# A change to a kernel

A Trainium2 kernel in raw Bass. Each change is traced through the code before it is run; then its result is given, and at the end why.

## The inputs

From the reference program:

~~~python
D_MODEL = 1024
BATCH = 1
SEQ = 512
DEPTH = 1
SSM_HEADS = 16
SSM_HEAD_DIM = 64
SSM_WIDTH = SSM_HEADS * SSM_HEAD_DIM
SSM_GROUPS = 2
SSM_STATE = 128
CONV_WIDTH = 4
CHUNK = 128
CONV_DIM = SSM_WIDTH + 2 * SSM_GROUPS * SSM_STATE
ATT_HEADS = 16
ATT_HEAD_DIM = 64
ATT_WIDTH = ATT_HEADS * ATT_HEAD_DIM
Q_BLOCK = 128
MIX_WIDTH = SSM_WIDTH + ATT_WIDTH
D_FF = 4 * D_MODEL
SPLITS = [SSM_WIDTH,
          SSM_WIDTH + CONV_DIM,
          SSM_WIDTH + CONV_DIM + SSM_HEADS,
          SSM_WIDTH + CONV_DIM + SSM_HEADS + ATT_WIDTH,
          SSM_WIDTH + CONV_DIM + SSM_HEADS + 2 * ATT_WIDTH,
          SSM_WIDTH + CONV_DIM + SSM_HEADS + 3 * ATT_WIDTH]
IN_COLS = SPLITS[-1] + ATT_HEADS
DEEPNORM_ALPHA = (2.0 * DEPTH) ** 0.25
DEEPNORM_BETA = (8.0 * DEPTH) ** -0.25
LN_EPS = 1e-5
RMS_EPS = 1e-5
CHUNK_2 = 64
N_PREV_CHUNKS = 8
BAND = N_PREV_CHUNKS + 1
D_MIX = D_MODEL
HEAD_DIM = 64
ATTN_WIDTH = D_MIX // 2
N_ATTN_HEADS = ATTN_WIDTH // HEAD_DIM
CONV_K = 3
def setup_inputs(seed=0):
    out = dict(first_inputs(seed))
    for name, value in second_inputs(seed + 1).items():
        if name != "x":
            out[name + "_2"] = value
    return out
def setup_inputs(seed=0):
    import zlib
    import numpy as np
    out = dict(_drawn_inputs(seed))
    spreads = {}
    factors = {'b_ada': 2.808,
     'conv_b': 8.0,
     'ssm_norm_w': 2.728,
     'ln1_b': 4.015,
     'ln2_b': 4.179,
     'q_norm_g_2': 8.0,
     'k_norm_g_2': 8.0,
     'rel_bias_2': 8.0}
    for name, (base, spread) in spreads.items():
        noise = np.random.default_rng([zlib.crc32(name.encode()), seed]).standard_normal(out[name].shape)
        drawn = base * np.exp(spread * noise) if base else spread * noise
        out[name] = __import__('jax').numpy.asarray(drawn.astype(out[name].dtype))
    for name, factor in factors.items():
        out[name] = (out[name] * factor).astype(out[name].dtype)
    return out
~~~

## The kernel

This version passes the check below. Parts that the changes do not touch are left out, as marked.

~~~python
from contextlib import ExitStack
import numpy as np
import concourse.bass as bass
from concourse import mybir
F32 = mybir.dt.float32
F32R = mybir.dt.float32r
ALU = mybir.AluOpType
ACT = mybir.ActivationFunctionType
AX = mybir.AxisListType.X
P = 128
S = 512
D = 1024
TB = S // P
KT = D // P
SSM_W, SSM_H, HD, ST = 1024, 16, 64, 128
# ... lines 16 to 28 left out
H2 = 8
CLIP = 128
NREL = 2 * CLIP + 1
SB = [(4, 384), (6, 0), (4, 0), (5, 0)]
# ... lines 33 to 61 left out
T_HID1 = 32
T_N2 = T_HID1 + 32
T_MIX = T_N2 + 8
T_N3 = T_MIX + 8
T_HID2 = T_N3 + 8
M_H, M_X1, M_HID1, M_N2, M_MIX, M_HID2 = 0, 8, 16, 48, 56, 60
R_H, R_SSM, R_ATT, R_X1, R_N2, R_ATT2, R_N3 = 0, 8, 16, 24, 32, 40, 44
ATT_BANKS = (6, 7, 2, 3, 6, 7, 4, 5)
XS_BANKS = (4, 5)
XBC_ORDER = (8, 9, 10, 11, 0, 1, 2, 3, 4, 5, 6, 7)
XS_ORDER = (8, 9, 0, 2, 4, 6, 1, 3, 5, 7)
SSM_BANKS = (0, 1, 2, 3, 4, 5, 0, 1)
# ... lines 74 to 79 stand in the diff
    def __init__(self, eng, sem):
        self.eng, self.sem, self.n, self.extra = eng, sem, 0, 0
    def __call__(self, ins):
        self.n += 1
        ins.then_inc(self.sem, 1)
        self.eng.wait_ge(self.sem, self.extra + self.n)
    def enter(self, i, per, first=0):
        self.start, self.per, self.extra = self.n, per, i * per - first * per
    def leave(self, times):
        assert self.n - self.start == self.per, (self.n - self.start, self.per)
        self.n, self.extra = self.start + times * self.per, 0
def build(nc, x, c, w_ada, b_ada, w_in, conv_w, conv_b, dt_bias, a_log, d_skip, ssm_norm_w, f_bias,
          attn_norm_w, w_out, ln1_g, ln1_b, w_ff_in, w_ff_out, ln2_g, ln2_b, norm1_g_2, w_in_2,
          q_norm_g_2, k_norm_g_2, rel_bias_2, conv_w_2, pool_w_2, pool_scale_2, w_out_2, norm2_g_2,
          w_mlp1_2, w_mlp2_2, out):
    with ExitStack() as ctx:
        def sb(name, shape, dt=F32):
            return ctx.enter_context(nc.sbuf_tensor(name, shape, dt))
        def sem(name):
            return ctx.enter_context(nc.semaphore(name))
        bank = [ctx.enter_context(nc.psum_tensor(f"bank{b}", [P, 512], F32)) for b in range(8)]
        raw = sb("raw", [P, 2, 2048])
        w_hi = sb("w_hi", [P, 2, 2048], F32R)
        w_lo = sb("w_lo", [P, 2, 2048], F32R)
# ... lines 104 to 107 left out
        for n in (1, 0):
            a_hi[n], a_lo[n] = sb(f"a_hi{n}", [P, KT, S], F32R), sb(f"a_lo{n}", [P, KT, S], F32R)
        tmp = sb("tmp", [P, 2, S])
        arena = sb("arena", [P, 22528])
        def view(at, *dims):
            n = int(np.prod(dims))
            v = arena[:, at:at + n]
            if len(dims) == 2:
                v = v.rearrange("p (a b) -> p a b", a=dims[0])
            elif len(dims) == 3:
                v = v.rearrange("p (a b c) -> p a b c", a=dims[0], b=dims[1])
            return v
        xtok = view(18432, TB, D)
        ada = view(0, 4, KT, 512)
        xbc = view(4096, CT, S)
        dtf = view(19456, 6, S)
        xs = view(10240, TB, D)
        btok = view(18432, TB, 2, ST)
        xc = view(19456, 1024)
        xd = view(20480, 1024)
        prev = view(21504, 1024)
        cbm = view(16384, 4, 2 * P)
        ada_late = [[view(18432 + 2048 * n, 2048) for n in range(2)], [view(10240 + 2048 * n, 2048) for n in range(2)]]
        off = view(5120, 1024)
        yacc = view(10240, TB, D)
        vtok = view(0, TB, D)
        att = view(4096, TB, D)
        ncb = view(8192, 2, S)
        ncm = view(9216, 2, S)
        qk = view(14336, 2, 4, S)
        prob = view(18432, 2, 1280)
        probT = view(20992, 1280)
        xre = view(0, TB, D)
        x1 = view(14336, TB, D)
        row = view(18432, 4, D)
        rl = view(0, 2, S)
        qkv2 = view(4096, 3, TB, 512)
        sq2 = view(0, TB, 512)
# ... lines 146 to 151 stand in the diff
        ident = sb("ident", [P, P])
        flip = sb("flip", [P, P])
        masks = sb("masks", [P, 2, P])
        keep = masks[:, 0]
        hide = masks[:, 1]
        poolw = masks
        ones = sb("ones", [P, P])
        vec_in = view(16384, 2, P)
        vec = sb("vec", [P, 2, P])
        cact = sb("cact", [P, KT])
        mod = sb("mod", [P, 80])
        col64 = sb("col64", [64, 4])
        dsk = sb("dsk", [P, SSM_H])
        dta = tmp[:, 0].rearrange("p (a b) -> p a b", a=8)
        ex2 = sb("ex", [P, 2, 3, SSM_H])
        st = sb("st", [P, 16])
        head_rs = sb("head_rs", [P, 64])
        st2 = sb("st2", [P, 64])
# ... lines 170 to 176 stand in the diff
        ext_d = nc.dram_tensor("ext_d", (H2, 512), F32).ap()
        v0, v1 = vec[:, 0, :], vec[:, 1, :]
        V_BADA, V_CONVW, V_CONVB, V_SSM = 0, 48, 96, 108
        V_ATT, V_N1, V_N2, V_CW2, V_PS, V_QG, V_KG, V_C = 0, 8, 16, 24, 30, 32, 33, 34
        V_LN = (42, 58)
        mxs, rsum, rinv = sb("mxs", [P, 2, 4]), sb("rsum", [P, 2, 4]), sb("rinv", [P, 2, 4])
        landed = [sem("landed0"), sem("landed1")]
        w_hi_made, w_lo_made, ticks = sem("w_hi_made"), sem("w_lo_made"), sem("ticks")
        evac = [sem("evac0"), sem("evac1")]
        even_done = sem("even_done")
        turned = sem("turned")
        tile_made, a_hi_made, a_lo_made = sem("tile_made"), sem("a_hi_made"), sem("a_lo_made")
        dve_link, act_link, pool_link = sem("dve_link"), sem("act_link"), sem("pool_link")
        cleared, consts = sem("cleared"), sem("consts")
        vecs_in, vecs_t, vecs_made, c_made = sem("vecs_in"), sem("vecs_t"), sem("vecs_made"), sem("c_made")
        x_in, small_in, mod_made = sem("x_in"), sem("small_in"), sem("mod_made")
        ada_in = [sem(f"ada_in{n}") for n in range(4)]
        late_in = [sem("late_in0"), sem("late_in1")]
        late_sum, col_mm, late_made = sem("late_sum"), sem("col_mm"), sem("late_made")
        ada_sum = sem("ada_sum")
        z_read, qk_read, yacc_read, yz_made = sem("z_read"), sem("qk_read"), sem("yacc_read"), sem("yz_made")
        dtf_abs, dtf_exp, a_col, scanned = sem("dtf_abs"), sem("dtf_exp"), sem("a_col"), sem("scanned")
        acs_out, cum_out, dta_t, dta_made = sem("acs_out"), sem("cum_out"), sem("dta_t"), sem("dta_made")
        tap_made, conv_act, xs_t, xs_made, cb_done, cb_evac = sem("tap_made"), sem("conv_act"), sem("xs_t"), sem("xs_made"), sem("cb_done"), sem("cb_evac")
        bc_in = [sem("bc_in0"), sem("bc_in1")]
        bc_sub, bc_exp, score_made = sem("bc_sub"), sem("bc_exp"), sem("score_made")
        ex_in, ex_made, xc_made, xd_made = sem("ex_in"), sem("ex_made"), sem("xc_made"), sem("xd_made")
        y_mm, st_mm, prev_made, y_made = sem("y_mm"), sem("st_mm"), sem("prev_made"), sem("y_made")
        y_sq, rs_made = sem("y_sq"), sem("rs_made")
        ncb_in = [sem("ncb_in0"), sem("ncb_in1")]
        ncm_made, s_mm, s_made, mx_made, p_made = sem("ncm_made"), sem("s_mm"), sem("s_made"), sem("mx_made"), sem("p_made")
        pt_t, pt_made, o_mm, o_made = sem("pt_t"), sem("pt_made"), sem("o_mm"), sem("o_made")
        rows_in, g_mm, g_made, xre_in, acc0 = sem("rows_in"), sem("g_mm"), sem("g_made"), sem("xre_in"), sem("acc0")
# ... lines 210 to 216 stand in the diff
        w_out_v = w_out[0].rearrange("(k p) n -> p k n", p=P)
        w_in2_v = w_in_2[0].rearrange("(k p) n -> p k n", p=P)
        w_out2_v = w_out_2[0].rearrange("(k p) n -> p k n", p=P)
        ff_v = [(w_ff_in[0].rearrange("(k p) n -> p k n", p=P), w_ff_out[0].rearrange("(k p) n -> p k n", p=P)),
                (w_mlp1_2[0].rearrange("(k p) n -> p k n", p=P), w_mlp2_2[0].rearrange("(k p) n -> p k n", p=P))]
        x_v = x[0].rearrange("(t p) d -> p t d", p=P)
        out_v = out[0].rearrange("(t p) d -> p t d", p=P)
        block = ctx.enter_context(nc.Block())
        def rows_of(vector, n):
            return vector.rearrange("a (k p) -> (a k) p", k=n)
        def at(i, per, const):
# ... lines 228 to 236 left out
        def _(sp):
            def load(i, per, u0, src, k, split=True):
                if split and not (isinstance(i, int) and i * per + u0 < 2):
                    sp.wait_ge(w_lo_made, at(i, per, u0 - 1))
                sp.dma_start(raw[:, u0 % 2].rearrange("p (k n) -> p k n", k=k), src).then_inc(landed[u0 % 2], 16)
            def columns(i, per, u0, w, col, split=True):
                load(i, per, u0, w[:, :, bass.ds(col, 256)], 8, split)
            def rows(i, per, u0, w, k, col, split=True):
                load(i, per, u0, w[:, bass.ds(k, 4), bass.ds(col, 512)], 4, split)
# ... lines 246 to 248 left out
            def late_ada(n):
                if n < 2:
                    sp.wait_ge(y_mm, 4)
                else:
                    sp.wait_ge(late_sum, n - 1)
                if n in (4, 5):
                    sp.wait_ge(y_sq, 4)
                    sp.wait_ge(turned, R_SSM + 8)
                col = 256 * (ADA_EARLY + n)
                sp.dma_start(late_slot(n).rearrange("p (k n) -> p k n", k=8), w_ada_v[:, :, col:col + 256])\
                    .then_inc(late_in[n % 2], 16)
            def ssd_row(ch):
                if ch >= 2:
                    sp.wait_ge(y_mm, ch - 1)
                else:
                    sp.wait_ge(acs_out, 16)
                sp.dma_start(bc[:, ch % 2], bass.AP(acs_d.tensor, ch * P, [[0, P], [S, 16], [1, P]]))\
                    .then_inc(bc_in[ch % 2], 16)
            def fox_row(h):
                if h >= 2:
                    sp.wait_ge(s_made, h - 1)
                sp.dma_start(ncb[:, h % 2], bass.AP(ncum_d.tensor, h * S, [[0, P], [1, S]]))\
                    .then_inc(ncb_in[h % 2], 16)
            def prelude():
                sp.wait_ge(cleared, 1)
                for at_, src, n, side in ((V_C, c, KT, 1), (V_BADA, b_ada, 48, 0), (V_CONVB, conv_b, CT, 0),
# ... lines 275 to 278 left out
                    sp.dma_start(vec_in[at_:at_ + n, side, :], src.rearrange("a (k p) -> (a k) p", k=n)).then_inc(vecs_in, 16)
                sp.dma_start(vec_in[V_CONVW:V_CONVW + 48, 0, :], conv_w[0].rearrange("i (k p) -> (i k) p", p=P)).then_inc(vecs_in, 16)
                sp.dma_start(vec_in[V_CW2:V_CW2 + 6, 1, :], conv_w_2[0].rearrange("i (k p) -> (i k) p", p=P)).then_inc(vecs_in, 16)
                for at_, src in ((V_QG, q_norm_g_2), (V_KG, k_norm_g_2)):
                    for half in range(2):
                        sp.dma_start(vec_in[at_:at_ + 1, 1, half * HD:half * HD + HD], src).then_inc(vecs_in, 16)
                sp.dma_start(xtok, x_v).then_inc(x_in, 16)
                for n in range(4):
                    sp.dma_start(ada[:, n], w_ada_v[:, :, n * 512:n * 512 + 512]).then_inc(ada_in[n], 16)
                sp.wait_ge(cleared, 3)
                unit = raw[:, 0].rearrange("p (k n) -> p k n", k=8)
                sp.dma_start(unit[:, :, 0:16], w_in_v[:, :, C_DT:C_DT + 16]).then_inc(landed[0], 16)
                sp.dma_start(unit[:, :, 32:48], w_in_v[:, :, C_F:C_F + 16]).then_inc(landed[0], 16)
                for dst, src in ((col64[0:16, 0:1], dt_bias), (col64[32:48, 0:1], f_bias), (col64[0:16, 2:3], a_log)):
                    sp.dma_start(dst, src.rearrange("a h -> h a")).then_inc(small_in, 16)
                sp.dma_start(dsk[:, :], bass.AP(d_skip.tensor, 0, [[0, P], [1, SSM_H]])).then_inc(small_in, 16)
            def feed_forward(u0, w1, w2):
                with sp.Fori(0, QUARTERS) as i:
# ... lines 297 to 302 left out
                columns(0, 0, U_XBC + b, w_in_v, C_XBC + P * XBC_ORDER[2 * b])
            ssd_row(0)
            ssd_row(1)
            four_rows(U_Z, w_in_v, 0, C_Z)
            ssd_row(2)
            ssd_row(3)
            for b, col in enumerate((C_Q, C_K)):
                columns(0, 0, U_QK + b, w_in_v, col)
            for half in range(2):
                for b in range(2):
                    rows(0, 0, U_V + 2 * half + b, w_in_v, 4 * b, C_V + 512 * half)
                late_ada(2 * half)
                late_ada(2 * half + 1)
            sp.wait_ge(cum_out, 16)
            sp.wait_ge(y_mm, 4)
            fox_row(0)
            fox_row(1)
            for b in range(2):
# ... lines 321 to 326 stand in the diff
                    u = U_QK1 + 2 + s // 2
                    if u < U_WO1:
                        columns(0, 0, u, w_in_v, (C_Q, C_K)[s // 2 % 2] + 256 * (2 + s // 4))
                    else:
                        n = u - U_WO1
                        rows(0, 0, u, w_out_v, 4 * (n % 2), 512 * (n // 2))
                if s < 10:
                    late_ada(6 + s)
            rows(0, 0, U_WO1 + 3, w_out_v, 4, 512)
            four_rows(U_WO2, w_out_v, KT, 0)
            feed_forward(U_FF1, *ff_v[0])
            four_rows(U_QKV2, w_in2_v, 0, 0)
# ... lines 339 to 345 left out
            sp.wait_ge(evac[0], 4 * (N_FF2[0] + 2 * QUARTERS))
            sp.dma_start(out_v[:, :, 0:512], x1[:, :, 0:512]).then_inc(out_sent, 16)
            for t in range(TB):
                sp.wait_ge(evac[1], 4 * (N_FF2[1] + 2 * QUARTERS - 1) + t + 1)
                sp.dma_start(out_v[:, t, 512:1024], x1[:, t, 512:1024]).then_inc(out_sent, 16)
            sp.wait_ge(out_sent, 16 * (TB + 1))
        @block.gpsimd
        def _(pool):
            link = Link(pool, pool_link)
            def constants():
# ... lines 356 to 358 left out
                for m in (ident[:], flip[:], hide):
                    link(pool.memset(m, 0.0))
                link(pool.memset(keep, 1.0))
                pool.memset(ones[:], 1.0).then_inc(consts, 1)
                pool.affine_select(out=ident[:], in_=ident[:], compare_op=ALU.not_equal, fill=1.0, base=0,
                                   pattern=[[-1, P]], channel_multiplier=1).then_inc(consts, 1)
                pool.affine_select(out=flip[:], in_=flip[:], compare_op=ALU.not_equal, fill=1.0, base=1 - P,
# ... lines 366 to 375 left out
            def inv_root(n, src, dst, scale, eps, signal, o=0):
                link(pool.tensor_scalar(st2[:, o:o + n], src, scale, eps, ALU.mult, ALU.add))
# ... lines 378 to 385 left out
            def lo(u0, i=0, per=0):
                pool.wait_ge(w_hi_made, at(i, per, u0 + 1))
                pool.tensor_tensor(w_lo[:, u0 % 2], raw[:, u0 % 2], w_hi[:, u0 % 2].bitcast(F32), ALU.subtract)\
                    .then_inc(w_lo_made, 1)
            def save_rows():
                pool.wait_ge(scanned, 5)
                pool.dma_start(acs_d, dtf[0:16, 1, :]).then_inc(acs_out, 16)
                pool.dma_start(ncum_d, dtf[32:48, 1, :]).then_inc(cum_out, 16)
            def fox_row(h):
                pool.wait_ge(ncb_in[h % 2], 16 * (h // 2 + 1))
                pool.tensor_tensor(ncm[:, h % 2].rearrange("p (i k) -> p i k", i=TB),
                                   ncb[:, h % 2].rearrange("p (i k) -> p i k", i=TB),
                                   hide.unsqueeze(1).broadcast_to([P, TB, P]), ALU.add).then_inc(ncm_made, 1)
# ... lines 399 to 408 stand in the diff
                    po = HD * (g % 2)
                    pool.dma_start(poolw[po:po + HD, g // 2, po:po + HD], pool_w_2[0, g]).then_inc(pool_in, 16)
            def relative_tiles():
                pool.wait_ge(ext_out, 32)
                pool.wait_ge(sum_made, 8)
# ... lines 414 to 420 stand in the diff
            pool.tensor_tensor(left(w_lo[:, 0]), left(raw[:, 0]), left(w_hi[:, 0].bitcast(F32)), ALU.subtract)\
                .then_inc(w_lo_made, 1)
            for u in range(U_XBC, U_XBC + 5):
                lo(u)
            save_rows()
            lo(U_XBC + 5)
            for u in range(U_Z, U_V + 4):
                lo(u)
            rms_root(0, RMS_EPS)
            lo(U_QK1)
            fox_row(0)
            fox_row(1)
# ... lines 433 to 481 left out
        def _(act):
            link = Link(act, act_link)
            def hi(u0, i=0, per=0, late=0):
# ... lines 485 to 488 left out
                act.activation(part(w_hi[:, u0 % 2]), part(raw[:, u0 % 2]), ACT.Copy).then_inc(w_hi_made, 1)
            def tile_hi(m0, buf, k):
                act.wait_ge(tile_made, m0 + 1)
                act.activation(a_hi[buf][:, k], tmp[:, m0 % 2], ACT.Copy).then_inc(a_hi_made, 1)
            def turned_hi(r0, buf, k, b, scale, bias=None):
                act.wait_ge(turned, r0 + k + 1)
                if bias is None:
                    act.activation(a_hi[buf][:, k], bank[b][:], ACT.Copy, scale=scale).then_inc(a_hi_made, 1)
                else:
                    act.activation(a_hi[buf][:, k], bank[b][:], ACT.Identity, scale=scale, bias=bias).then_inc(a_hi_made, 1)
            def read_rows(u0, s, dst, scale=None):
                for t in range(TB):
                    act.wait_ge(ticks, 2 * u0 + 3 + t // 2)
                    act.activation(dst(t), bank[4 * s + t][:], ACT.Copy, scale=scale(t) if scale else 1.0).then_inc(evac[s], 1)
# ... lines 503 to 515 left out
            def copy_probT(h, dst):
                if h:
                    act.wait_ge(o_mm, h)
                for m, (b, n) in enumerate(zip(PT_BANKS[h // 16], (4, 4, 2))):
                    act.wait_ge(pt_t, 3 * h + m + 1)
                    act.activation(dst[:, 512 * m:512 * m + n * P], bank[b][:, 0:n * P], ACT.Copy).then_inc(pt_made, 1)
# ... lines 522 to 535 left out
            def g_row(turn, b, place):
                for half in range(2):
                    act.wait_ge(g_mm, 2 * turn + half + 1)
                    act.activation(row[:, place, 512 * half:512 * half + 512], bank[b + half][:], ACT.Copy).then_inc(g_made, 1)
# ... lines 540 to 552 left out
            def copy_xs(m):
# ... lines 554 to 557 left out
                act.activation(dst, bank[XS_BANKS[m % 2]][:], ACT.Copy).then_inc(xs_made, 1)
# ... lines 559 to 607 left out
            def qk_tile(g, j, u, b):
                act.wait_ge(ticks, 2 * u + j + 1)
                act.activation(qk[:, g % 2, j], bank[b][:], ACT.Copy, scale=HD ** -0.5 if j < 2 else 1.0).then_inc(qk_read, 1)
# ... lines 611 to 623 left out
            squares(0, xs, view(16384, D), yz_made, lambda t: t + 1)
# ... lines 625 to 629 left out
            def wo1_tile(n):
# ... lines 631 to 634 left out
                t, half = n % 4, n // 4
                act.activation(yacc[:, t, 512 * half:512 * half + 512], bank[n % 2][:], ACT.Copy,
# ... lines 637 to 643 left out
                if s >= 2:
                    copy_probT(s - 2, probT)
                if s < 12:
                    if s % 2 == 0:
                        hi(U_QK1 + s // 2 + 1)
                    qk_tile(s // 4 + 1, s % 4, U_QK1 + 2 * (s // 4), s % 2)
                if 1 <= s < 17:
                    h = s - 1
                    probabilities(h, lambda q: prob[:, h % 2, QO[q]:QO[q] + (q + 1) * P], prob[:, h % 2])
                for n in WO1_TILES[s]:
                    wo1_tile(n)
# ... lines 655 to 660 stand in the diff
            act.wait_ge(ticks, 2 * U_WO1 + 8)
            for n in (6, 7):
                wo1_tile(n)
            for k in range(4, KT):
                turned_hi(R_ATT, 1, k, ATT_BANKS[k], v1[:, V_ATT + k:V_ATT + k + 1])
            hi(U_WO2 + 1)
            squares(1, att, tmp[:].rearrange("p a b -> p (a b)"), o_made, lambda t: 16)
            hi(U_WO2 + 2)
            hi(U_WO2 + 3)
            hi(U_WO2 + 4)
            for k in range(KT):
# ... lines 672 to 674 left out
            hi(U_QKV2 + 1)
            for k in range(KT):
                turned_hi(R_N2, 0, k, k, mod[:, 64 + k:65 + k], mod[:, 72 + k:73 + k])
            junk = view(10240, D)
            hi(U_QKV2 + 2)
            squares(2, x1, junk, ln_made, lambda t: 4 + t + 1)
            act.wait_ge(rs_made, 3)
            for n in range(3):
                if n:
                    hi(U_QKV2 + 2 * n + 1)
                    hi(U_QKV2 + 2 * n + 2)
                read_rows(U_QKV2 + 2 * n, n % 2, lambda t: qkv2[:, n, t], lambda t: st[:, 4 + t:5 + t])
# ... lines 687 to 692 stand in the diff
                    hi(U_CP + s // 2 + 2)
                if 1 <= s < 9:
                    def score(q):
                        b, o = SB[q]
                        return bank[b][:, o:o + (q + 1) * P]
                    probabilities(16 + s - 1, score, prob2[:, (s - 1) % 2])
                if s >= 2:
                    copy_probT(16 + s - 2, prob2T)
                if s == 6:
                    tile_hi(M_MIX, 1, 4)
                    tile_hi(M_MIX + 1, 1, 5)
# ... lines 704 to 717 left out
        def _(dve):
            link = Link(dve, dve_link)
            def tile_lo(t0, m0, buf, k, i=0, per=0):
                dve.wait_ge(a_hi_made, at(i, per, t0 + 1))
                dve.tensor_tensor(a_lo[buf][:, k], tmp[:, m0 % 2], a_hi[buf][:, k].bitcast(F32), ALU.subtract)\
# ... lines 723 to 726 left out
            def split_affine(t0, m0, buf, scale, bias):
                for k in range(KT):
                    dve.wait_ge(a_hi_made, t0 + k + 1)
                    tmp_free(t0 + k)
                    dve.tensor_scalar(tmp[:, k % 2], bank[k][:], scale(k), bias(k), ALU.mult, ALU.add).then_inc(tile_made, 1)
                    dve.wait_ge(tile_made, m0 + k + 1)
                    tile_lo(t0 + k, m0 + k, buf, k)
            def split_turned(t0, buf, scale, banks, k0=0):
                for k in range(len(banks)):
                    dve.wait_ge(a_hi_made, t0 + k + 1)
                    dve.scalar_tensor_tensor(a_lo[buf][:, k0 + k], bank[banks[k]][:], scale(k), a_hi[buf][:, k0 + k].bitcast(F32),
                                             ALU.mult, ALU.subtract).then_inc(a_lo_made, 1)
# ... lines 739 to 747 left out
            def output(h, dst):
# ... lines 749 to 753 left out
                dve.tensor_tensor(dst, bank[3][:, 256:512].rearrange("p (t d) -> p t d", t=TB),
                                  rinv[:, 1].unsqueeze(2).broadcast_to([P, TB, HD]), ALU.mult).then_inc(o_made, 1)
            def half_stats(t, half):
                ins = dve.bn_stats(stat[:, 2 * t + half], x1[:, t, 512 * half:512 * half + 512])
                if half:
                    link(ins)
                    dve.bn_aggr(mv[:, t], stat[:, 2 * t:2 * t + 2].rearrange("p a b -> p (a b)")).then_inc(ln_var, 1)
            def normalize(turn, t):
                dve.wait_ge(ln_rs, 4 * turn + t + 1)
                dve.tensor_scalar(x1[:, t], x1[:, t], mv[:, t, 0:1], st[:, 8 + t:9 + t], ALU.subtract, ALU.mult).then_inc(xhat_made, 1)
            def gain(turn):
                dve.wait_ge(turned, (R_X1, R_N2)[turn] + 8)
                dve.wait_ge(rows_in, 32 * turn + 32)
                for t in range(TB):
                    link(dve.tensor_tensor(x1[:, t], x1[:, t], row[:, 1], ALU.mult))
                    dve.tensor_tensor(x1[:, t], x1[:, t], row[:, 2], ALU.add).then_inc(ln_made, 1)
# ... lines 770 to 774 left out
            def feed_forward(u0, t0, m0, n0, p0, i, add):
# ... lines 776 to 783 left out
                for b in range(2):
                    for t in range(TB):
                        wait_row(u0 + 4 + 2 * b, p0 + b, t, i, 8, 2)
                        dve.wait_ge(evac[b], at(i, 8, 4 * (n0[b] + 1) + t))
                        add(b, t, slice(512 * b, 512 * b + 512))
            def weigh(acc, src, before, signal):
# ... lines 790 to 792 left out
                for k in range(1, KT):
                    ins = dve.scalar_tensor_tensor(acc, src(k), cact[:, k:k + 1], acc, ALU.mult, ALU.add)
# ... lines 795 to 801 left out
            def start():
# ... lines 803 to 810 left out
                link(dve.tensor_tensor(mod[:, 0:16], bank[7][:, 256:272], v0[:, V_BADA:V_BADA + 16], ALU.add))
                dve.tensor_scalar(mod[:, 8:16], mod[:, 8:16], 1.0, None, ALU.add).then_inc(mod_made, 1)
                split_affine(T_H, M_H, 0, lambda k: mod[:, 8 + k:9 + k], lambda k: mod[:, k:k + 1])
            def late_mod():
                link(dve.tensor_scalar(mod[:, 16:24], mod[:, 16:24], 1.0, None, ALU.add))
                link(dve.tensor_scalar(mod[:, 32:48], mod[:, 32:48], 1.0, None, ALU.add))
# ... lines 817 to 820 left out
                dve.tensor_tensor(mod[:, 56:64], mod[:, 56:64], mod[:, 24:32], ALU.add).then_inc(late_made, 1)
            def softplus(part):
                W = [dtf[0:64, n] for n in range(6)]
                if part == 0:
# ... lines 825 to 829 left out
                    dve.tensor_scalar(W[0], bank[0][0:64, :], col64[:, 0:1], col64[:, 1:2], ALU.add, ALU.mult).then_inc(evac[0], 4)
                    dve.wait_ge(evac[0], 4)
                    dve.scalar_tensor_tensor(W[1], W[0], -1.0, W[0], ALU.mult, ALU.max).then_inc(dtf_abs, 1)
                elif part == 1:
                    dve.wait_ge(dtf_exp, 1)
                    link(dve.tensor_scalar(W[3], W[2], 2.0, None, ALU.add))
# ... lines 836 to 839 left out
                    for n in range(17, 9, -2):
                        link(dve.scalar_tensor_tensor(W[5], W[5], 1.0 / n, W[4], ALU.add, ALU.mult))
                else:
                    for n in range(9, 1, -2):
                        link(dve.scalar_tensor_tensor(W[5], W[5], 1.0 / n, W[4], ALU.add, ALU.mult))
                    link(dve.scalar_tensor_tensor(W[5], W[5], 1.0, W[3], ALU.add, ALU.mult))
                    link(dve.tensor_scalar(W[0], W[0], 0.0, None, ALU.max))
                    link(dve.scalar_tensor_tensor(W[0], W[5], 2.0, W[0], ALU.mult, ALU.add))
                    link(dve.tensor_scalar(W[2], W[0], col64[:, 3:4], None, ALU.mult))
                    for ch in range(TB):
                        cols = slice(ch * P, ch * P + P)
                        dve.tensor_tensor_scan(dtf[0:16, 1, cols], ones[0:16, :], dtf[0:16, 2, cols], 0.0,
                                               ALU.mult, ALU.add).then_inc(scanned, 1)
                    dve.tensor_tensor_scan(dtf[32:48, 1, :], ones[32:48, 0:1].broadcast_to([16, S]), dtf[32:48, 2, :], 0.0,
                                           ALU.mult, ALU.add).then_inc(scanned, 1)
            def convolve(n):
                q = XBC_ORDER[n]
                dve.wait_ge(tap_made, n + 1)
                for lag in (1, 2, 3):
                    w = V_CONVW + (3 - lag) * CT + q
                    ins = dve.scalar_tensor_tensor(xbc[:, q, lag:], bank[n % 4][:, 0:S - lag], v0[:, w:w + 1],
                                                   xbc[:, q, lag:], ALU.mult, ALU.add)
# ... lines 862 to 867 left out
            def per_head(ap):
                return ap.unsqueeze(2).broadcast_to([P, SSM_H, HD])
# ... lines 870 to 873 left out
            def mask_cb():
                for b in range(2):
                    dve.wait_ge(cb_done, b + 1)
                    dve.tensor_tensor(cbm[:, 2 * b:2 * b + 2].rearrange("p a (g l) -> p (a g) l", g=2),
                                      bank[6 + b][:].rearrange("p (a l) -> p a l", a=4),
                                      keep.unsqueeze(1).broadcast_to([P, 4, P]), ALU.mult).then_inc(cb_evac, 1)
            def ssd():
                dve.wait_ge(cum_out, 16)
                def decay_in(ch):
# ... lines 883 to 886 left out
                    dve.tensor_tensor(ex2[:, ch % 2, 2], b[:, :, P - 1], acs, ALU.subtract).then_inc(ex_in, 1)
                    dve.wait_ge(ex_made, 3 * ch + 3)
                    link(dve.tensor_tensor(b, b, acs.unsqueeze(2).broadcast_to([P, SSM_H, P]), ALU.subtract))
# ... lines 890 to 902 left out
                for ch in range(TB):
# ... lines 904 to 906 left out
                    c4 = cbm[:, ch].rearrange("p (g l) -> p g l", g=2).unsqueeze(2).broadcast_to([P, 2, 8, P])
# ... lines 908 to 911 left out
                    if ch:
                        for g in range(2):
                            part = slice(512 * g, 512 * g + 512)
                            d = e[:, 0, 8 * g:8 * g + 8].unsqueeze(2).broadcast_to([P, 8, HD])
                            ins = dve.tensor_tensor(by_head(off[:, part]), by_head(bank[2 + g][:]), d, ALU.mult)
                        link(ins)
                        link(dve.tensor_tensor(yc, off, yc, ALU.add))
                    for g in range(2):
                        part = slice(512 * g, 512 * g + 512)
                        dve.tensor_tensor(yc[:, part], bank[g][:], yc[:, part], ALU.add).then_inc(y_made, 1)
                    if ch < TB - 1:
                        if ch:
                            link(dve.tensor_tensor(by_head(prev), by_head(prev), per_head(e[:, 1]), ALU.mult))
                        for g in range(2):
                            part = slice(512 * g, 512 * g + 512)
                            if ch:
                                dve.tensor_tensor(prev[:, part], bank[4 + g][:], prev[:, part], ALU.add).then_inc(prev_made, 1)
# ... lines 929 to 936 left out
            def fox_scores(h):
                dve.wait_ge(ncm_made, h + 1)
# ... lines 939 to 941 left out
                if h == 14:
                    dve.wait_ge(col_mm, 4 + N_LATE)
                    link(dve.tensor_tensor(mod[:, 16:48], bank[6][:, ADA_COL:ADA_COL + 32], v0[:, V_BADA + 16:V_BADA + 48], ALU.add))
                for q in range(TB):
                    b, o = SB[q]
                    dst = prob[:, h % 2, QO[q]:QO[q] + (q + 1) * P]
                    if q:
                        dve.tensor_tensor(dst[:, 0:q * P], bank[b][:, o:o + q * P], ncb[:, h % 2, 0:q * P], ALU.add)
                    ins = dve.tensor_tensor(dst[:, q * P:q * P + P], bank[b][:, o + q * P:o + q * P + P],
                                            ncm[:, h % 2, q * P:q * P + P], ALU.add)
# ... lines 952 to 955 left out
            def short_conv():
                for n in range(2):
# ... lines 958 to 961 left out
                    for lag in (1, 2):
                        w = v1[:, V_CW2 + 4 - 2 * lag + n:V_CW2 + 5 - 2 * lag + n]
                        link(dve.scalar_tensor_tensor(y[:, lag:], z[:, 0:S - lag], w, y[:, lag:], ALU.mult, ALU.add))
# ... lines 965 to 968 left out
            def pool_counts():
                cnt = pinv[:, 1]
                link(dve.tensor_tensor_scan(cnt, ones[:, 0:16], ones[:, 0:16], 0.0, ALU.mult, ALU.add))
# ... lines 972 to 974 left out
            def pooling(n):
                if n == 0:
                    pool_counts()
                for n in (n,):
                    u, m = cp[:, 6 + n], cp[:, 2 + n]
                    src, at_ = u, 0
                    for lag in (1, 2) if n == 0 else (1, 2, 4, 8):
                        dst = cp[:, at_]
                        link(dve.tensor_copy(dst[:, 0:lag], src[:, 0:lag]))
                        link(dve.tensor_tensor(dst[:, lag:], src[:, lag:], src[:, 0:S - lag], ALU.add))
                        src, at_ = dst, 1 - at_
                    for po, place, w in ((0, at_, 2 if n == 0 else 8), (64, 1 - at_, 4 if n == 0 else 16)):
                        h = slice(po, po + 64)
                        link(dve.tensor_tensor(m[h, 0:16], cp[h, place, 0:16], pinv[h, n], ALU.mult))
                        link(dve.tensor_tensor(m[h, 0:16], m[h, 0:16], u[h, 0:16], ALU.subtract))
                        ins = dve.scalar_tensor_tensor(m[h, 16:], cp[h, place, 16:], 1.0 / w, u[h, 16:], ALU.mult, ALU.subtract)
# ... lines 991 to 1002 left out
            def head_norm():
# ... lines 1004 to 1010 left out
                for n in range(2):
                    q = qkv2[:, n].rearrange("p t (h d) -> p (t h) d", d=HD)
                    dve.tensor_tensor(q, q, head_rs[:, 32 * n:32 * n + 32].unsqueeze(2).broadcast_to([P, 32, HD]), ALU.mult)\
# ... lines 1014 to 1046 left out
            for t in range(TB):
                link(dve.scalar_tensor_tensor(yacc[:, t], xre[:, t], ALPHA, yacc[:, t], ALU.mult, ALU.add))
            dve.wait_ge(rs_made, 2)
            dve.wait_ge(g_made, 2)
            for half in range(2):
                for t in range(TB):
                    part = slice(512 * half, 512 * half + 512)
                    wait_row(U_WO2 + 2 * half, P_WO2 + half, t)
                    dve.scalar_tensor_tensor(x1[:, t, part], bank[4 * half + t][:], st[:, 4 + t:5 + t], row[:, 0, part],
                                             ALU.mult, ALU.mult).then_inc(evac[half], 1)
                    dve.wait_ge(evac[half], 4 * N_WO2[half] + t + 1)
                    dve.tensor_tensor(x1[:, t, part], x1[:, t, part], yacc[:, t, part], ALU.add).then_inc(sum_made, 1)
                    dve.wait_ge(sum_made, 4 * half + t + 1)
                    half_stats(t, half)
                    if half and t:
# ... lines 1062 to 1066 left out
            def accumulate(b, t, part):
                dve.tensor_tensor(yacc[:, t, part], bank[4 * b + t][:], yacc[:, t, part], ALU.add).then_inc(evac[b], 1)
            def accumulate_last(b, t, part):
# ... lines 1070 to 1072 left out
                dve.scalar_tensor_tensor(x1[:, t, part], x1[:, t, part], ALPHA, yacc[:, t, part], ALU.mult, ALU.add).then_inc(sum_made, 1)
                dve.wait_ge(sum_made, 8 + 4 * b + t + 1)
                half_stats(t, b)
                if b and t:
                    normalize(1, t - 1)
            with dve.Fori(0, QUARTERS - 1) as i:
                feed_forward(U_FF1, T_HID1, M_HID1, N_FF1, P_FF1, i, accumulate)
            dve.wait_ge(g_made, 4)
            dve.wait_ge(ln_made, 4)
            feed_forward(U_FF1, T_HID1, M_HID1, N_FF1, P_FF1, QUARTERS - 1, accumulate_last)
            normalize(1, TB - 1)
            split_affine(T_N2, M_N2, 0, lambda k: mod[:, 64 + k:65 + k], lambda k: mod[:, 72 + k:73 + k])
            gain(1)
            head_norm()
            def read_cp(n):
# ... lines 1088 to 1093 stand in the diff
                    dve.wait_ge(q2_t, 4 * n + k + 1)
                    dve.tensor_scalar(qkT2[:, n, k], bank[3 + k][:], v1[:, V_QG + n:V_QG + n + 1],
                                      HD ** -0.5 if n == 0 else 1.0, ALU.mult, ALU.mult).then_inc(q2_made, 1)
                if n == 0:
                    read_cp(1)
            for s in range(10):
                if s < 6:
                    read_cp(2 + s)
                if s >= 2:
                    h = s - 2
# ... lines 1104 to 1109 stand in the diff
                elif s == 6:
                    pooling(0)
                    split_conv()
                elif s == 7:
                    pooling(1)
            split_pool()
            split_turned(T_MIX + 4, 1, lambda k: 1.0, range(4))
            for half in range(2):
                for t in range(TB):
                    part = x1[:, t, 512 * half:512 * half + 512]
                    wait_row(U_WO3 + 2 * half, P_WO3 + half, t)
                    dve.tensor_tensor(part, bank[4 * (1 - half) + t][:], part, ALU.add).then_inc(evac[1 - half], 1)
            split_turned(T_N3, 0, lambda k: v1[:, V_N2 + k:V_N2 + k + 1], N3_BANKS)
            def add_scaled(b, t, part):
                dve.scalar_tensor_tensor(x1[:, t, part], bank[4 * b + t][:], st[:, 12 + t:13 + t], x1[:, t, part],
                                         ALU.mult, ALU.add).then_inc(evac[b], 1)
# ... lines 1126 to 1129 left out
        def _(pe):
# ... lines 1131 to 1171 left out
            def turn_blocks(src, banks, ready, set_free):
                for half in range(2):
                    if half:
                        set_free()
                    for t in range(TB):
                        if half == 0:
                            ready(t)
                        for k in range(4 * half, 4 * half + 4):
# ... lines 1180 to 1201 left out
            def sum_columns(src, b, col, n, signal):
                for h in range(n):
                    last = pe.matmul(bank[b][:, col + h:col + h + 1], src[:, P * h:P * h + P], ones[:, 0:1], start=True, stop=True)
# ... lines 1205 to 1235 left out
            def g_row(col, b):
                for half in range(2):
                    for k in range(4):
                        m = col + 4 * half + k
                        last = pe.matmul(bank[b + half][:, k * P:k * P + P], mod[:, m:m + 1].broadcast_to([P, P]), ident[:],
# ... lines 1241 to 1365 left out
            for s in range(18):
# ... lines 1367 to 1376 left out
                if s < 16:
# ... lines 1378 to 1386 left out
                    q_, k_ = qk[po:po + HD, (s // 4) % 2, tile], qk[po:po + HD, (s // 4) % 2, 2 + tile]
                    for q in range(TB):
                        b, o = SB[q]
                        last = pe.matmul(bank[b][:, o:o + (q + 1) * P], q_[:, P * q:P * q + P], k_[:, 0:(q + 1) * P],
# ... lines 1391 to 1427 left out
            turn_blocks(x1, range(KT), norm_ready(1, N_QKV2), lambda: pe.wait_ge(evac[1], 4 * N_QKV2[1]))
            pe.wait_ge(a_lo_made, T_N2 + 4)
            row_pair(U_QKV2, 0, N_QKV2[0], 0, T_N2)
            row_pair(U_QKV2 + 2, 1, N_QKV2[1], 0)
            row_pair(U_QKV2 + 4, 0, N_QKV2[0] + 1, 0)
            pe.wait_ge(evac[1], 4 * N_WO3[1])
            for t in range(TB):
                last = pe.matmul(bank[4][:, P * t:P * t + P], st[:, 4 + t:5 + t].broadcast_to([P, P]), ident[:], start=True, stop=True)
            last.then_inc(rrow_mm, 1)
            pe.wait_ge(evac[0], 4 * N_WO3[0])
            def cp_tile(n):
                if n >= 2:
# ... lines 1440 to 1449 stand in the diff
                        last = pe.transpose(bank[3 + k][:, P * t:P * t + P], qkv2[:, n, t, P * k:P * k + P], ident[:])
                    last.then_inc(q2_t, 1)
# ... lines 1452 to 1458 stand in the diff
                if s < 6:
                    cp_tile(2 + s)
                if s >= 2:
                    h = s - 2
                    values(16 + h, prob2T, lambda k: qkv2[:, 2, k, h * HD:h * HD + HD])
                if s < 8:
                    if s:
                        pe.wait_ge(p_made, 4 * (16 + s))
                    po, tile = HD * (s % 2), s // 2
                    q_, k_ = qkT2[po:po + HD, 0, tile], qkT2[po:po + HD, 1, tile]
# ... lines 1469 to 1482 stand in the diff
                    pe.wait_ge(pool_in, 64)
                    for n in range(2):
                        pe.wait_ge(m_made, n + 1)
                        pe.matmul(bank[CP_BANKS[n]][:], poolw[:, n, :], cp[:, 2 + n], start=True, stop=True).then_inc(m_mm, 1)
            pe.wait_ge(p_made, 4 * 24)
            pe.wait_ge(tile_made, M_MIX + 4)
            row_half(U_WO3, 0, 1, 1, 4, True, False, lambda kk: T_MIX + kk - 3)
            pe.wait_ge(pt_made, 3 * 24)
            pe.wait_ge(o_made, 24)
            turn(att2, 4)
            row_half(U_WO3, 1, 1, 1, 0, False, True, lambda kk: T_MIX + 4 + kk + 1)
# ... lines 1494 to 1500 left out
_INS = ["x", "c", "w_ada", "b_ada", "w_in", "conv_w", "conv_b", "dt_bias", "a_log", "d_skip", "ssm_norm_w", "f_bias",
        "attn_norm_w", "w_out", "ln1_g", "ln1_b", "w_ff_in", "w_ff_out", "ln2_g", "ln2_b", "norm1_g_2", "w_in_2",
        "q_norm_g_2", "k_norm_g_2", "rel_bias_2", "conv_w_2", "pool_w_2", "pool_scale_2", "w_out_2", "norm2_g_2",
# ... lines 1504 to 1519 left out
~~~

## The check

Each version is built for the chip and then run in the instruction-level simulator with its race detector on. The run must end, and the outputs must be finite and agree with the reference within bounds. A version can fail by a data race, a semaphore race, a deadlock, NaN or inf, wrong values, a read of memory that it has not written, or a refusal by the build. The simulator fills memory that was never written with NaN and refuses most reads of bytes that still belong to an earlier tile. The race detector takes semaphore waits and drains, with what follows from them, as order. Queue order serves between TensorE's matmuls and transposes, except in the row-tile case below; on another engine it does not order a compute instruction's write after an earlier compute instruction's read, whatever the distance. It also counts as data races, when nothing orders them, two engines on one PSUM bank and 32-partition quadrant, reads included; two matmuls from different row tiles of one tiling mode into one bank and quadrant; and two Pool instructions in which different Q7 cores both read or both write the same 16 partitions, the cores being counted from each operand's start partition. A wait on an engine's compute instruction covers its earlier compute instructions. Most reads of SBUF or PSUM bytes last written under another tensor's name are refused, padding included.

## Change 1, to the kernel above

~~~diff
--- before.py
+++ after.py
@@ -74,6 +74,7 @@
 ADA_COL = 256
 PT_BANKS = ((7, 2, 3), (1, 2, 3))
 CP_BANKS = (0, 7)
+REL_BANKS = ((5, 6), (1, 2))
 N3_BANKS = (4, 5, 6, 7, 0, 1, 2, 3)
 WO1_TILES = ((),) * 12 + ((0,), (1,), (2,), (3,), (4, 5), ())
 class Link:
@@ -146,6 +147,7 @@
         qkT2 = view(10240, 2, 4, S)
         cp = view(18432, 8, S)
         relt = view(2048, 2, H2, P)
+        rel_row = view(22272, 256)
         prob2 = view(4096, 2, 1280)
         prob2T = view(6656, 1280)
         att2 = view(0, TB, 512)
@@ -170,7 +172,6 @@
         stat = sb("stat", [P, 8, 6])
         mv = sb("mv", [P, TB, 2])
         nhalf = sb("nhalf", [P, 64])
-        relc = sb("relc", [P, H2])
         pinv = sb("pinv", [P, 2, 16])
         acs_d = nc.dram_tensor("acs_d", (16, S), F32).ap()
         ncum_d = nc.dram_tensor("ncum_d", (16, S), F32).ap()
@@ -210,7 +211,9 @@
         cp_read, rrow_mm, rrow_made, r2_made, xhat_made = sem("cp_read"), sem("rrow_mm"), sem("rrow_made"), sem("r2_made"), sem("xhat_made")
         ln_var, ln_rs, ln_made, sum_made = sem("ln_var"), sem("ln_rs"), sem("ln_made"), sem("sum_made")
         qk_sq, qk_rs, qk_made, q2_t, q2_made = sem("qk_sq"), sem("qk_rs"), sem("qk_made"), sem("q2_t"), sem("q2_made")
+        rel_raw, ext_made = sem("rel_raw"), sem("ext_made")
         ext_out, rel_in, rel_made, pool_in = sem("ext_out"), sem("rel_in"), sem("rel_made"), sem("pool_in")
+        rel_flip, bias_made = sem("rel_flip"), sem("bias_made")
         m_made, m_mm, out_sent = sem("m_made"), sem("m_mm"), sem("out_sent")
         w_in_v = w_in[0].rearrange("(k p) n -> p k n", p=P)
         w_ada_v = w_ada[0].rearrange("(k p) n -> p k n", p=P)
@@ -321,6 +324,7 @@
                 columns(0, 0, U_QK1 + b, w_in_v, (C_Q, C_K)[b] + 256)
             late_ada(4)
             late_ada(5)
+            sp.dma_start(rel_row[0:H2], rel_bias_2[0][:, 1:NREL]).then_inc(rel_raw, 16)
             for s in range(14):
                 fox_row(s + 2)
                 if s % 2 == 0:
@@ -399,10 +403,15 @@
             def load_row(n, src):
                 pool.dma_start(row[:, n], bass.AP(src.tensor, 0, [[0, P], [1, D]])).then_inc(rows_in, 16)
             def relative():
-                rb = rel_bias_2.tensor
-                pool.dma_start(ext_d[:, 0:NREL], rel_bias_2[0]).then_inc(ext_out, 16)
-                pool.dma_start(ext_d[:, NREL:NREL + P].unsqueeze(2), bass.AP(rb, NREL - 1, [[NREL, H2], [0, P], [1, 1]]), allow_slow_non_contiguous=True).then_inc(ext_out, 16)
-                pool.dma_start(relc[0:1, :].unsqueeze(2), bass.AP(rb, NREL - 1, [[0, 1], [NREL, H2], [1, 1]]), allow_slow_non_contiguous=True).then_inc(rel_in, 16)
+                pool.wait_ge(rel_raw, 16)
+                pool.wait_ge(ncm_made, 5)
+                pool.memset(rel_row[32:32 + H2, 0:P], 0.0).then_inc(ext_made, 1)
+                pool.wait_ge(ext_made, 1)
+                link(pool.tensor_scalar(rel_row[0:H2, 0:255], rel_row[0:H2, 0:255], rel_row[0:H2, 255:256], None, ALU.subtract))
+                pool.memset(rel_row[0:H2, 255:256], 0.0).then_inc(ext_made, 1)
+                pool.wait_ge(ext_made, 2)
+                pool.dma_start(ext_d[:, 1:NREL], rel_row[0:H2, 0:256]).then_inc(ext_out, 16)
+                pool.dma_start(ext_d[:, NREL:NREL + P], rel_row[32:32 + H2, 0:P]).then_inc(ext_out, 16)
             def pool_weights():
                 link(pool.memset(poolw[:], 0.0))
                 for g in range(4):
@@ -414,7 +423,7 @@
                 for n in range(2):
                     pool.dma_start(relt[:, n], bass.AP(ext_d.tensor, 1 + CLIP * n, [[1, P], [512, H2], [1, P]]))\
                         .then_inc(rel_in, 16)
-                pool.wait_ge(rel_in, 48)
+                pool.wait_ge(rel_in, 32)
                 pool.memset(relt[0:64, 0, :, 0:64], NEG).then_inc(rel_made, 1)
             constants()
             pool.wait_ge(w_hi_made, 1)
@@ -655,6 +664,7 @@
             g_row(0, 4, 0)
             for k in range(4):
                 turned_hi(R_ATT, 1, k, ATT_BANKS[k], v1[:, V_ATT + k:V_ATT + k + 1])
+            act.wait_ge(ext_out, 32)
             g_row(1, 4, 3)
             act.wait_ge(ticks, 2 * U_WO1 + 7)
             hi(U_WO2)
@@ -687,6 +697,11 @@
             act.wait_ge(rrow_mm, 1)
             act.activation(tmp[:, 1], bank[4][:], ACT.Copy).then_inc(rrow_made, 1)
             hi(U_CP + 1)
+            act.wait_ge(rel_flip, 1)
+            for n in range(2):
+                for half in range(2):
+                    act.activation(relt[:, 1 - n, 4 * half:4 * half + 4].rearrange("p s k -> p (s k)"), bank[REL_BANKS[n][half]][:], ACT.Copy)\
+                        .then_inc(bias_made, 1)
             hi(U_CP + 2)
             for s in range(10):
                 if s in (2, 4):
@@ -1088,6 +1103,18 @@
                 dve.wait_ge(rrow_made, 1)
                 dve.wait_ge(ticks, 2 * U_CP + n + 1)
                 dve.tensor_tensor(cp[:, n], bank[CP_BANKS[n % 2]][:], tmp[:, 1], ALU.mult).then_inc(cp_read, 1)
+            def add_relative(s):
+                if s == 0:
+                    dve.wait_ge(bias_made, 4)
+                for q in range(TB):
+                    b, o = SB[q]
+                    n = (q + 1) * P
+                    if q == 0:
+                        dve.tensor_tensor(bank[b][:, o:o + P], bank[b][:, o:o + P], relt[:, 1, s], ALU.add)
+                    else:
+                        near = bank[b][:, o + n - 2 * P:o + n].rearrange("p (a k) -> p a k", a=2)
+                        last = dve.tensor_tensor(near, near, relt[:, :, s], ALU.add)
+                link(last)
             read_cp(0)
             for n in range(2):
                 for k in range(4):
@@ -1104,6 +1131,7 @@
                     output(16 + h, att2[:, :, h * HD:h * HD + HD])
                 if s < 8:
                     dve.wait_ge(s_mm, 16 + s + 1)
+                    add_relative(s)
                     maxima(16 + s, lambda q: bank[SB[q][0]][:, SB[q][1]:SB[q][1] + (q + 1) * P])
                 if s == 5:
                     short_conv()
@@ -1440,10 +1468,17 @@
                     pe.wait_ge(cp_read, n - 1)
                 column_tile(U_CP + n // 2, n % 2, 0, bank[CP_BANKS[n % 2]][:])
             cp_tile(0)
+            pe.wait_ge(rel_made, 1)
+            for n in range(2):
+                for s in range(H2):
+                    last = pe.matmul(bank[REL_BANKS[n][s // 4]][:, P * (s % 4):P * (s % 4) + P], relt[:, n, s, :], flip[:], start=True, stop=True)
+            last.then_inc(rel_flip, 1)
             pe.wait_ge(rrow_made, 1)
             for n in range(2):
                 pe.wait_ge(qk_made, n + 1)
                 for k in range(4):
+                    if n == 0 and k == 2:
+                        pe.wait_ge(bias_made, 2)
                     if n:
                         pe.wait_ge(q2_made, k + 1)
                     for t in range(TB):
@@ -1452,7 +1487,7 @@
                 if n == 0:
                     cp_tile(1)
             pe.wait_ge(q2_made, 8)
-            pe.wait_ge(rel_made, 1)
+            pe.wait_ge(bias_made, 4)
             for s in range(10):
                 if s >= 2:
                     probs_t(16 + s - 2, prob2[:, s % 2])
@@ -1469,14 +1504,7 @@
                     for q in range(TB):
                         b, o = SB[q]
                         n = (q + 1) * P
-                        pe.matmul(bank[b][:, o:o + n], q_[:, P * q:P * q + P], k_[:, 0:n], start=True, stop=False)
-                        if q >= 2:
-                            far = (q - 1) * P
-                            pe.matmul(bank[b][:, o:o + far], ones[0:1, 0:P], relc[0:1, s:s + 1].broadcast_to([1, far]),
-                                      start=False, stop=False)
-                        if q >= 1:
-                            pe.matmul(bank[b][:, o + n - 2 * P:o + n - P], relt[:, 1, s, :], flip[:], start=False, stop=False)
-                        last = pe.matmul(bank[b][:, o + n - P:o + n], relt[:, 0, s, :], flip[:], start=False, stop=True)
+                        last = pe.matmul(bank[b][:, o:o + n], q_[:, P * q:P * q + P], k_[:, 0:n], start=True, stop=True)
                     last.then_inc(s_mm, 1)
                 if s == 8:
                     pe.wait_ge(cp_read, 8)
~~~

### Trace

1. Hunks in order.
- `REL_BANKS = ((5, 6), (1, 2))` is new.
- `rel_row = view(22272, 256)` is new, in the last 256 columns of `arena`.
- `relc` goes.
- Semaphores `rel_raw`, `ext_made`, `rel_flip`, `bias_made` are added.
- SP loads `rel_bias_2[0][:, 1:NREL]` into `rel_row[0:8]` after `late_ada(5)`.
- Pool's `relative()` subtracts column 255, zeroes it, zeroes a second strip on partitions 32:40, and stores both to `ext_d`. The `rel_in` count falls from 48 to 32.
- ACT waits `ext_out` 32 before `g_row(1, 4, 3)`, and copies four flipped banks back into `relt`.
- DVE gains `add_relative(s)`.
- - PE flips `relt` once per `(n, s)`, has its wait on `rel_made` moved up behind `cp_tile(0)`, gains waits on `bias_made`, and loses the bias matmuls of the scores.

2. Is the arithmetic still the reference's? Row index 256 of the bias is the far value. Taking it from every entry of a head shifts a whole softmax row by one constant, which cancels. `ext_d[1:257]` holds differences and `ext_d[257:385]` holds zeros. The `relt` loads read `1 + 128n + p + k`: for n=0 that is 1..255, for n=1 129..383. All of it is written, and `ext_d[0]` is never read. The old far block covered `(q-1)*P` columns with the constant, which is now zero. The values agree.

3. Who held columns 22272..22527 before SP's load? `xtok` (18432..22527), `dtf` (19456..22527), `prev` (21504..22527) and the late slot 20480..22527 did. SP has passed `acs_out`, `cum_out` and `y_mm` 4. `late_ada(5)` waits `late_sum` 4, so the slots of n=0..3 are consumed. `late_slot` is left out; the `n in (4, 5)` waits on `y_sq` suggest the later slots lie over `xs`. `probT` is 20992..22271, so it stops one column short. `prob` ends at 20991. The region is free.

4. Who overwrites it afterwards? `row` is 18432..22527, and place 3 is 21504..22527, written by `g_row(1, 4, 3)`. The new `act.wait_ge(ext_out, 32)` requires both stores to be complete first. Places 1 and 2 end at 21503, and place 0 ends at 19455. `cp` comes much later. Closed by that wait.

5. Pool's sequence in `relative()`. `rel_raw` 16 covers the load. `memset(rel_row[32:40, 0:128])` starts at partition 32, so core 0 works on partitions that core 2 serves in a full-width instruction. Could it race with an earlier `fox_row`? `wait_ge(ncm_made, 5)` orders it after h=4 and everything before that. `ext_made` 1 then orders it ahead of later instructions. The subtraction writes columns 0..254 and reads 255 as a `[8, 1]` scalar, so the operands do not overlap. `link` waits before column 255 is zeroed, and `ext_made` 2 precedes both DMAs. The order inside the function is sound.

6. Could `ncm_made` 5 deadlock? Pool itself raises it in `fox_row`. The call site of `relative()` is among the left-out lines 433 to 481. A call before `fox_row(4)` would hang, and a full-width Pool instruction between `fox_row(4)` and the call could be a core race. The printed lines show neither. SP issues the `rel_raw` load before `fox_row(2)`, so it cannot wait on Pool's later rows.

7. The ACT wait on `ext_out` sits before `hi(U_WO2)`. If Pool ran `lo(U_WO2)` before `relative()`, there would be a cycle. The constant 5 points to a call among the Fox heads, well ahead of that; the line is unseen.

8. PE flip and its banks. Before `cp_tile(0)` PE waits `evac[1]` (banks 4..7) and `evac[0]` (banks 0..3), so banks 5, 6, 1, 2 are evacuated. Each bank takes four 128-column results with `start=True, stop=True`. A later start clears bits, not data, and nothing accumulates. `cp_tile(0)` uses bank 0 and the row turn uses bank 4, so neither meets the flip.

9. ACT copies, with n=0 into `relt[:, 1]` and n=1 into `relt[:, 0]`. Could ACT overwrite `relt[:, 1]` while PE still reads it for n=1? `last.then_inc(rel_flip, 1)` comes after all sixteen matmuls and matmuls complete in order, so no. The Pool memset and the DMA loads are ordered through `rel_in`, `rel_made` and `rel_flip`.

10. Reuse of the banks. Transposes go to bank `3 + k`: 3, 4, 5, 6. At n=0, k=2 PE waits `bias_made` 2, which is n=0's banks 5 and 6, both copied. Bank 4 has `rrow_made`. Banks 1 and 2 return only in `probs_t` (s=2), after `bias_made` 4. `cp_tile(1)` uses bank 7.

11. Is there a cycle around the flip? PE waits `rel_made` after `cp_tile(0)`. Pool's `relative_tiles` needs `ext_out`, `sum_made` 8 and its two loads. ACT does `hi(U_CP + 1)` before waiting `rel_flip`, and `hi(U_CP + 2)` after it. A Pool `lo(U_CP + 2)` ahead of `relative_tiles` would close a loop, and that placement is left out. ACT's copies need nothing from the later transposes.

12. `add_relative`, s=0: q=0 adds `relt[:, 1, 0]` at bank 4, 384..511. q=1: bank 6, 0..255. q=2: bank 4, 128..383. q=3: bank 5, 256..511. For q≥1 the first 128 columns get `relt[:, 0]`, the n=1 off-diagonal tile, and the last get the n=0 tile, as the removed matmuls did. Shapes are `[P, 2, 128]` on both sides. Each instruction has one PSUM input, and the fp32 write to PSUM is legal. The footprints are disjoint.

13. Ordering around it. DVE waits `s_mm` 16+s+1, then `bias_made` 4 at s=0. `link(last)` waits on q=3, which covers the earlier three before `maxima` reads. The Trainium skill's Vector engine page warns that the drain does not make a same-engine read-after-write safe; this wait supplies the order. At s=5 and s=7 the same holds. Does PE touch banks 4, 5, 6 meanwhile? After score s it issues `probs_t` (1, 2, 3), `cp_tile` (0, 7) and `values` (3). The next scores wait `p_made`, which follows ACT's read.

14. `relt` lifetime: columns 2048..4095. `att2` is 0..2047, `prob2` starts at 4096, `cp` is at 18432. It survives to s=7.

15. Removed waits: `rel_in` loses only the `relc` load, and 32 matches two loads. `relc` has no user left in the printed lines. No printed line yields a fault. The riskiest new access is ACT's overwrite of `rel_row` through row place 3, closed by `act.wait_ge(ext_out, 32)`. What remains is the unseen Pool call order, where a deadlock would be the likeliest failure. A pass is forecast.

Verdict before the run: it passes the check (chance of passing: 80 in 100).

### Result

The version passed the check. It also gave the right result on a Trainium2 chip.

## Why change 1 passed

A near version failed with a data race:

~~~text
RaceCondition: Single-core race (core 0)
WRITE(arena) without proper synchronization with prior op WRITE(arena) that updates late_in1 to 32, but this WRITE only waited on late_in1 >= 16. Both are SDMA packets (numbered per (queue, engine) ring, over the whole run, in the order their producers registered them): prior is packets on HWDGE queue of SP (qSPDynamicHW) engines 0,1,2,3,4,5,6,7,8,9,10,11,12,13,14,15 (#52 on engine 0); current is packets on HWDGE queue of SP (qSPDynamicHW) engines 0,1,2,3,4,5,6,7 (#53 on engine 0): the two DMAs spray these bytes over their engines differently (or the simulator does not know which engine moves  [cut]
[cut]
~~~

From that version to this one:

~~~diff
--- before.py
+++ after.py
@@ -319,5 +319,4 @@
             sp.wait_ge(cum_out, 16)
             sp.wait_ge(y_mm, 4)
-            sp.dma_start(rel_row[0:H2], rel_bias_2[0][:, 1:NREL]).then_inc(rel_raw, 16)
             fox_row(0)
             fox_row(1)
@@ -326,4 +325,5 @@
             late_ada(4)
             late_ada(5)
+            sp.dma_start(rel_row[0:H2], rel_bias_2[0][:, 1:NREL]).then_inc(rel_raw, 16)
             for s in range(14):
                 fox_row(s + 2)
@@ -405,5 +405,7 @@
             def relative():
                 pool.wait_ge(rel_raw, 16)
+                pool.wait_ge(ncm_made, 5)
                 pool.memset(rel_row[32:32 + H2, 0:P], 0.0).then_inc(ext_made, 1)
+                pool.wait_ge(ext_made, 1)
                 link(pool.tensor_scalar(rel_row[0:H2, 0:255], rel_row[0:H2, 0:255], rel_row[0:H2, 255:256], None, ALU.subtract))
                 pool.memset(rel_row[0:H2, 255:256], 0.0).then_inc(ext_made, 1)
@@ -663,4 +665,5 @@
             for k in range(4):
                 turned_hi(R_ATT, 1, k, ATT_BANKS[k], v1[:, V_ATT + k:V_ATT + k + 1])
+            act.wait_ge(ext_out, 32)
             g_row(1, 4, 3)
             act.wait_ge(ticks, 2 * U_WO1 + 7)
~~~

The place most likely to break is the SP load into `rel_row`. `rel_row` is columns 22272..22527, inside `view(20480, 2048)`, which is 20480..22527, and SP's earlier `late_ada` DMAs write there.

The near version issued the load before `fox_row(0)`. SP's last late wait then stood in `late_ada(3)`: `sp.wait_ge(late_sum, n - 1)`, that is 2. This covers n=0 and n=1, hence `late_in1` >= 16. The DMA of n=3 makes the second increment of `late_in1`, to 32, and could still be writing. The message names exactly that: a prior write that updates `late_in1` to 32, and a later SP write that waited only on 16. It spans 8 engines, likely the 8-partition `rel_row` load.

The passing version puts the load after `late_ada(5)`, whose wait is `late_sum` 4, so n=0..3 have landed and been summed. The rule, from the DMA page, is that two DMAs from one queue that write the same bytes are not ordered by the queue; a completion wait orders them.

The near diff also adds `pool.wait_ge(ncm_made, 5)`, `pool.wait_ge(ext_made, 1)` and `act.wait_ge(ext_out, 32)`. The printed part of the message shows nothing about these; what each prevents alone is not run.

The trace in hindsight. Step 3 decided it: it closes the load against the late slots with "`late_ada(5)` waits `late_sum` 4", the line that separates this version from the near one. Step 15 ranks ACT's write of row place 3 as the riskiest access; the near version, which lacked that wait as well, was reported for the load of step 3 instead, so what the wait prevents is not shown.

Steps 3, 6, 7 and 11 leaned on left-out lines: `late_slot`, the place where `relative()` is called, and the Pool `lo` order. The pass settles that those lines give no deadlock and no race in the simulator. The right result on the chip agrees, though one such run does not prove the order.

To carry over. When a new DMA lands in a recycled buffer, find the last earlier DMA into those bytes, even on the same queue, and count whether the semaphore value already waited for covers that transfer and not just the one before it.
